# A change to a kernel

A Trainium2 kernel in raw Bass. Each change is traced through the code before it is run; then its result is given, and at the end why.

## The inputs

From the reference program:

~~~python
D_MODEL = 1024
BATCH = 1
SEQ = 512
DEPTH = 1
GRID_W = 64
CTX_LEN = 256
N_Q_HEADS = 8
N_KV_HEADS = 2
HEAD_DIM = 64
GROUP = N_Q_HEADS // N_KV_HEADS
ATTN_DIM = N_Q_HEADS * HEAD_DIM
KV_DIM = N_KV_HEADS * HEAD_DIM
CONV_DIM = D_MODEL - ATTN_DIM
MIX_DIM = ATTN_DIM + CONV_DIM
CONV_K = 3
OFF_K = ATTN_DIM
OFF_V = OFF_K + KV_DIM
OFF_B = OFF_V + KV_DIM
OFF_C = OFF_B + CONV_DIM
OFF_U = OFF_C + CONV_DIM
MIX_IN_DIM = OFF_U + CONV_DIM
D_FF = 2816
N_MOD = 9
ROPE_THETA = 10000.0
Q_BLOCK = 128
ATTN_SCALE = HEAD_DIM ** -0.5
EPS = 1e-6
D_MIX = D_MODEL
RET_HEADS = 4
RET_WIDTH = D_MIX // 2
RET_DK = RET_WIDTH // RET_HEADS
RET_DV = RET_WIDTH // RET_HEADS
GLA_HEADS = 4
GLA_WIDTH = D_MIX - RET_WIDTH
GLA_DV = GLA_WIDTH // GLA_HEADS
GLA_DK = GLA_DV // 2
GLA_RANK = 16
GLA_GATE_NORM = 16.0
CHUNK = 64
ROPE_BASE = 10000.0
N_KEYS = 128
N_EXPERTS = N_KEYS * N_KEYS
PEER_HEADS = 8
PEER_TOPK = 16
PEER_DQ = 256
PEER_BLOCK = 128
N_MOD_2 = 6
IN_COLS = sum(IN_SIZES)
def setup_inputs(seed=0):
    out = dict(first_inputs(seed))
    for name, value in second_inputs(seed + 1).items():
        if name != "x":
            out[name + "_2"] = value
    return out
def setup_inputs(seed=0):
    import zlib
    import numpy as np
    out = dict(_drawn_inputs(seed))
    spreads = {}
    factors = {'norm_ffn1': 4.836,
     'q_norm': 8.0,
     'k_norm': 8.0,
     'attn_out_norm': 3.888,
     'conv_out_norm': 3.896,
     'norm_ffn2': 5.283,
     'norm1_w_2': 5.11,
     'norm2_w_2': 4.561,
     'gla_gk_bias_f_2': 7.121,
     'gla_gk_bias_b_2': 7.716,
     'norm_f_w_2': 2.837}
    for name, (base, spread) in spreads.items():
        noise = np.random.default_rng([zlib.crc32(name.encode()), seed]).standard_normal(out[name].shape)
        drawn = base * np.exp(spread * noise) if base else spread * noise
        out[name] = __import__('jax').numpy.asarray(drawn.astype(out[name].dtype))
    for name, factor in factors.items():
        out[name] = (out[name] * factor).astype(out[name].dtype)
    return out
~~~

## The kernel

This version passes the check below. Parts that the changes do not touch are left out, as marked.

~~~python
from contextlib import ExitStack
import concourse.bass as bass
import numpy as np
from concourse import mybir
F32 = mybir.dt.float32
F32R = mybir.dt.float32r
U32 = mybir.dt.uint32
I32 = mybir.dt.int32
ALU = mybir.AluOpType
ACT = mybir.ActivationFunctionType
AX_X = mybir.AxisListType.X
ds = bass.ds
P = 128
D = 1024
KD = D // P
T = 512
C = 256
TC = T + C
HALF = TC // 2
FF = 2816
FT = FF // P
EPS = 1e-6
W_RING = 4
TILE = KD * P
SLOT = 4096
# ... lines 26 to 34 stand in the diff
CHUNK = 64
NCH = T // CHUNK
GATE_NORM = 16.0
PEER_H, PEER_K, N_KEYS = 8, 16, 128
SLOTS = PEER_H * PEER_K
RING = 8
CREDIT = 2
UNIT = {}
# ... lines 43 to 49 left out
    UNIT[_name] = _at
# ... lines 51 to 64 left out
TILE_FREE = [0] * W_RING + TILE_END[:-W_RING]
# ... lines 66 to 77 left out
N_BIAS = ADA_TILES + MOD_TILES
CONST = {}
# ... lines 80 to 86 stand in the diff
N_DX, N_DC = 896, 640
N_DIST = T + N_DC
# ... lines 89 to 93 left out
def constants():
    t = np.zeros((P, N_CONST), np.float32)
    def put(name, value):
        at, n = CONST[name]
        t[:, at:at + n] = value
    p = np.arange(P)
    put("ident", np.eye(P))
    put("ones", 1.0)
    put("blk64", (p[:, None] // 64 == p[None, :] // 64) / 64)
    pairs, halves = np.zeros((P, P)), np.zeros((P, P))
    pairs[p[0::2] + 1, p[0::2]], pairs[p[0::2], p[0::2] + 1] = -1.0, 1.0
    halves[p[:64] + 64, p[:64]], halves[p[:64], p[:64] + 64] = -1.0, 1.0
    put("swap_pairs", pairs)
    put("swap_halves", halves)
    for kv in range(KV_HEADS):
        put(f"dup{kv}", p[:, None] == kv * 64 + p[None, :] % 64)
    same = p[:, None] // CHUNK == p[None, :] // CHUNK
    put("causal_f", same & (p[:, None] <= p[None, :]))
    put("causal_b", same & (p[:, None] >= p[None, :]))
    reset = np.ones(TC)
# ... lines 114 to 119 stand in the diff
        put(f"mean{n}", 1.0 / n)
    tok, rope = np.arange(T), []
    for name, dim, place in (("pairs", HD, (p % 64) // 2), ("halves", 128, p % 64)):
        n = dim // 4
        inv = (np.float32(10000.0) ** (-np.arange(n, dtype=np.float32) / n)).astype(np.float32)
        ang = np.concatenate([(tok // 64).astype(np.float32)[:, None] * inv,
                              (tok % 64).astype(np.float32)[:, None] * inv], 1).T
# ... lines 127 to 132 stand in the diff
            return ctx.enter_context(nc.sbuf_tensor(name, [parts, cols], dt))
        def sb_split(name, cols):
# ... lines 135 to 138 left out
        def sem(name):
            return ctx.enter_context(nc.semaphore(name))
        acc = pb("acc", [P, 4, 512])
        mod_ps = pb("mod_ps", [P, 512])
        sums = pb("sums", [P, 2, 512])
        misc = pb("misc", [P, 512])
        cst = sb("cst", N_CONST)
# ... lines 146 to 148 left out
        modw = sb("modw", 2 * TILE)
        arena, arena_parts = sb_split("arena", 17148)
        vec = sb("vec", 256)
        cond = sb("cond", 32)
        mods = sb("mods", 2 * N_BIAS)
# ... lines 154 to 157 left out
        tmp = sb("tmp", TC)
        rows1, rows2 = tmp[:, 0:P], tmp[:, P:2 * P]
        logs = tmp
# ... lines 161 to 167 stand in the diff
        def v_(name, j=0, n=1):
            at = ROWS[name][0] + j
            return vec[:, at:at + n]
        ident, ones = c_("ident"), c_("ones")
# ... lines 172 to 176 left out
        hi512r, lo512r = (hid_parts[:, KD * TC * i:KD * TC * i + KD * T].rearrange("p (j t) -> p j t", j=KD) for i in range(2))
# ... lines 178 to 184 stand in the diff
        hgate = halfg[:, :].rearrange("p (n k c) -> p n k c", n=2, k=KD)
        sq = squares[:, :].rearrange("p (s t) -> p s t", s=2)
        def ar(at, *shape):
            n = int(np.prod(shape))
            v = arena[:, at:at + n]
            if len(shape) == 2:
                return v.rearrange("p (a b) -> p a b", a=shape[0])
            if len(shape) == 3:
                return v.rearrange("p (a b c) -> p a b c", a=shape[0], b=shape[1])
            return v
        def hi(at, *shape):
            n = int(np.prod(shape))
            v = hid[:, at:at + n]
            if len(shape) == 2:
                return v.rearrange("p (a b) -> p a b", a=shape[0])
# ... lines 200 to 207 stand in the diff
        sg = squares[:, 0:1024].rearrange("p (s t) -> p s t", s=2)
        qT, kT = ar(0, 4, T), ar(2048, TC)
        kdup, vtok = ar(2816, 2, TC), ar(4352, 6, P)
# ... lines 211 to 221 left out
        DX, DC = hi(3072, 2, N_DX), hi(4864, 2, N_DC)
# ... lines 223 to 246 left out
        stage = [pm(1232 + 16 * i, 16).bitcast(U32) for i in range(2)]
# ... lines 248 to 250 left out
        tok_loaded, tok2_loaded = sem("tok_loaded"), sem("tok2_loaded")
        const_loaded, vec_loaded = sem("const_loaded"), sem("vec_loaded")
        dist_loaded, keys_loaded = sem("dist_loaded"), sem("keys_loaded")
        w_loaded = [sem(f"w_loaded{i}") for i in range(W_RING)]
# ... lines 255 to 264 stand in the diff
        sq_ready, sq_used, rstd_ready = sem("sq_ready"), sem("sq_used"), sem("rstd_ready")
        h_scaled, h_ready, x1_ready = sem("h_scaled"), sem("h_ready"), sem("x1_ready")
        silu_ready = sem("silu_ready")
        dve_step, act_step = sem("dve_step"), sem("act_step")
        normed = sem("normed")
        copied = sem("copied")
        negmax_ready, exp_ready, prob_ready = sem("negmax_ready"), sem("exp_ready"), sem("prob_ready")
        probT_ready, probT_act, probT_dve = sem("probT_ready"), sem("probT_act"), sem("probT_dve")
        o_ready, o_copied = sem("o_ready"), sem("o_copied")
        mods_ready, conv_ready = sem("mods_ready"), sem("conv_ready")
        pairs_loaded, halves_loaded = sem("pairs_loaded"), sem("halves_loaded")
        decay_abs, decay_exp, la_ready, ln_ready = sem("decay_abs"), sem("decay_exp"), sem("la_ready"), sem("ln_ready")
        dist_arg, dist_exp, dist_done = sem("dist_arg"), sem("dist_exp"), sem("dist_done")
        gla_arg, gla_exp, gla_kd, gla_qk = sem("gla_arg"), sem("gla_exp"), sem("gla_kd"), sem("gla_qk")
        gla_states, gla_o = sem("gla_states"), sem("gla_o")
        rowsrc_ready, tile_read, tile_done = sem("rowsrc_ready"), sem("tile_read"), sem("tile_done")
        down_loaded = [sem(f"down_loaded{i}") for i in range(RING)]
        up_loaded = [sem(f"up_loaded{i}") for i in range(RING)]
# ... lines 283 to 292 left out
        def pairs(eng, steps, body, first=0):
            for s in range(first):
                body(s // 2, s % 2)
            if steps // 2 > first // 2:
                with eng.Fori(first // 2, steps // 2) as i:
                    for p in range(2):
                        body(i, p)
            if steps % 2:
                body(steps // 2, 0)
        def emptied(eng, u):
            eng.wait_ge(acc_free[u % 2], u // 2 + CREDIT)
        @block.tensor
        def _(pe):
            n = Tally()
            for p in range(2):
                pe.sem_inc(acc_free[p], 1)
# ... lines 309 to 311 left out
            def product(o, w, x, k, last):
                return nc.tensor.matmul(o, w, x, start=(k == 0), stop=(k == last))
            def stat(tiles, t, weights):
                for j in range(tiles):
# ... lines 316 to 321 left out
                    else:
                        for hf in range(2):
                            mm = product(sums[:, hf, 0:HALF], weights, sq[:, s, hf * HALF:(hf + 1) * HALF], j, tiles - 1)
# ... lines 325 to 336 stand in the diff
                nc.tensor.matmul(o, wh, low, start=False, stop=False)
                return nc.tensor.matmul(o, wl, high, start=False, stop=last)
# ... lines 339 to 349 left out
            nc.tensor.transpose(misc[:, 0:N_ROWS], rows1[0:N_ROWS, :], ident[0:N_ROWS, 0:N_ROWS])
            nc.tensor.transpose(misc[:, 128:128 + N_BIAS], rows2[0:N_BIAS, :],
# ... lines 352 to 368 stand in the diff
                        b = 2 * (u0 % 2)
                        pe.wait_ge(acc_free[u0 % 2], i * halves + (u0 // 2 + 1))
                        for m in range(2):
                            s = s0 + 2 * sub + m
                            if hf == 0:
                                pe.wait_ge(w_ready, i * 4 + (s + 1))
                            for k in range(KD):
                                if isinstance(i, int) and q == 0 and m == 0:
                                    pe.wait_ge(h_ready, h_before + k + 1)
# ... lines 378 to 394 stand in the diff
                    for hf in range(halves):
                        u0 = base + p * halves + hf
                        b = 2 * (u0 % 2)
                        pe.wait_ge(acc_free[u0 % 2], i * halves + (u0 // 2 + 1))
                        for f in range(FT):
# ... lines 400 to 411 stand in the diff
                for hf in range(halves):
                    for i, k in enumerate(order):
                        if arriving and hf == 0:
# ... lines 415 to 492 left out
            stat(4, T, c_("mean512"))
            for t in range(KD):
# ... lines 495 to 501 stand in the diff
                to_features(UNIT["tokens2"] + r, tok2[:, r, :])
            stat(KD, T, c_("mean1024"))
            stat(KD, TC, c_("mean1024"))
# ... lines 505 to 564 left out
            for d in range(2):
                base = UNIT[f"gla{d}"]
# ... lines 567 to 593 left out
                def gla_out(h):
                    emptied(pe, base + 5 + h)
                    for r in range(4):
                        nc.tensor.matmul(banks[h][:, r * P:(r + 1) * P], gv[:, r, h * P:(h + 1) * P],
                                         gP[:, h % 2, r * P:(r + 1) * P], start=(d == 0 and r == 0), stop=False,
                                         skip_group_check=True)
# ... lines 600 to 666 left out
                    nc.tensor.matmul(acc[:, b + hf, :], c_("zero"), cst[:, 0:512], start=True, stop=False, skip_group_check=True)
# ... lines 668 to 677 left out
                    mm = nc.tensor.matmul(acc[:, b + hf, :], c_("zero"), cst[:, 0:512], start=False, stop=True, skip_group_check=True)
                mm.then_inc(tile_done, 1)
        @block.scalar
        def _(act):
# ... lines 682 to 693 left out
            def halves(o):
# ... lines 695 to 709 left out
            def shift(norm, high, low, tile, t, stage):
                act.wait_ge(mods_ready, stage)
# ... lines 712 to 721 left out
            def ahead(s):
                s += W_RING
                if s < N_TILES:
# ... lines 725 to 762 stand in the diff
            for name in ("q_norm", "k_norm"):
                for hf in range(2):
                    at = ROWS[name][0]
                    act.dma_start(rows1[at:at + 1, hf * 64:(hf + 1) * 64], a[name]).then_inc(vec_loaded, 16)
            act.dma_start(rows2[0:ADA_TILES, :], flat(a["b_ada"]).rearrange("(r q) -> r q", q=P)).then_inc(vec_loaded, 16)
            act.dma_start(rows2[ADA_TILES:N_BIAS, :], flat(a["b_mod_2"]).rearrange("(r q) -> r q", q=P)).then_inc(vec_loaded, 16)
            act.dma_start(dec[:, 0:4], a["ret_decay_f_2"].to_broadcast([P, 4])).then_inc(vec_loaded, 16)
            act.dma_start(dec[:, 4:8], a["ret_decay_b_2"].to_broadcast([P, 4])).then_inc(vec_loaded, 16)
# ... lines 771 to 776 stand in the diff
                run(x_[:, :, r * P:(r + 1) * P], wide(b).rearrange("p (j t) -> p j t", j=KD), ACT.Copy).then_inc(acc_free[u % 2], 1)
            act.wait_ge(vec_ready, 1)
            for blk, pair in enumerate((("c", "c_ctx"), ("c_2", "c_ctx_2"))):
                for w, name in enumerate(pair):
                    run(cnd[:, blk, :, w], v_(name, 0, KD), ACT.Silu).then_inc(cond_ready, 1)
# ... lines 782 to 785 left out
            run(dec[:, 16:24], dec[:, 8:16], ACT.Exp, scale=-1.0).then_inc(decay_exp, 1)
# ... lines 787 to 797 stand in the diff
            def take(name, t, o, func=ACT.Copy, cols=T):
# ... lines 799 to 831 left out
            for step in range(32 + 4):
# ... lines 833 to 847 left out
                if step >= 7 and (step - 7) % 4 == 0 or step == 35:
# ... lines 849 to 851 left out
                    run(mixT[rows, h // 2, :], misc[rows, :], ACT.Copy).then_inc(o_copied, 1)
# ... lines 853 to 862 left out
            def behind(name):
                s = TILE_OF[name]
                for j in range(KD - W_RING):
                    ahead(s + j)
# ... lines 867 to 873 stand in the diff
                emptied(act, UNIT["tokens2"])
                emptied(act, UNIT["tokens2"] + 1)
# ... lines 876 to 939 left out
            for d in range(2):
                base = UNIT[f"gla{d}"]
# ... lines 942 to 1012 left out
            for t in range(4):
                first = t * PEER_H
# ... lines 1015 to 1021 left out
        def _(dve):
# ... lines 1023 to 1031 left out
            def free(ins, u):
                ins.then_inc(acc_free[u % 2], 1)
            def wide(b, cols=1024):
                return acc[:, b:b + 2, :].rearrange("p a n -> p (a n)")[:, 0:cols]
            def halves(o):
# ... lines 1037 to 1040 left out
            def scale(norm, high, low, part, t, tile):
                kinds = ((0, 0, T), (1, T, TC))[:1 if t == T else 2]
                for j in range(KD + 1):
                    if j < KD:
                        for c, lo, up_to in kinds:
                            ins = V.scalar_tensor_tensor(low[:, j, lo:up_to], x_[:, j, lo:up_to], gain[:, norm, j, c:c + 1], rstd[:, lo:up_to],
                                                         ALU.mult, ALU.mult)
                        ins.then_inc(h_scaled, 1)
                    if j >= 1:
                        dve.wait_ge(h_high, 8 * norm + j)
                        for c, lo, up_to in kinds:
                            ins = V.scalar_tensor_tensor(part[:, j - 1, lo:up_to], low[:, j - 1, lo:up_to],
                                                         mod[:, tile + j - 1, c:c + 1], high[:, j - 1, lo:up_to], ALU.add, ALU.subtract)
                        ins.then_inc(h_ready, 1)
            def low_of(part, y, high, j, count):
# ... lines 1056 to 1065 stand in the diff
                for norm, name, tile in gain_of:
                    ins = V.scalar_tensor_tensor(gain[:, norm], mod[:, tile:tile + KD, :], 1.0,
                                                 v_(name, 0, KD).unsqueeze(2).to_broadcast([P, KD, 2]), ALU.add, ALU.mult)
                for ffn, tile in half_of:
# ... lines 1070 to 1108 stand in the diff
                        u0 = base + p * sides + hf
                        dve.wait_ge(acc_ready, i * 2 * sides + (u0 + 1))
                        at, b = 0, 2 * (u0 % 2)
                        parts = [(0, 0, T)] if sides == 1 else [(0, 0, HALF)] if hf == 0 else [(0, HALF, T), (1, T, TC)]
                        for kind, lo, hi_ in parts:
                            x1 = resid[:, ds(i * 2 * TC + (p * TC + lo), hi_ - lo)]
                            ins = V.scalar_tensor_tensor(x1, acc[:, b, at:at + hi_ - lo],
                                                         halfg[:, ds(i * 4 + (16 * ffn + 2 * p + kind), 1)], x1,
# ... lines 1117 to 1124 stand in the diff
                b = unit(u)
                free(V.tensor_copy(x_[:, :, r * P:(r + 1) * P], wide(b).rearrange("p (j t) -> p j t", j=KD)), u)
            dve.wait_ge(vec_turned, 1)
            V.tensor_copy(vec[:, 0:N_ROWS], misc[:, 0:N_ROWS])
            V.tensor_copy(vec[:, 128:128 + N_BIAS], misc[:, 128:128 + N_BIAS]).then_inc(vec_ready, 1)
# ... lines 1130 to 1135 stand in the diff
            dve.wait_ge(decay_exp, 1)
            z, s_, s2, series, least = (dec[:, 16 + 8 * i:24 + 8 * i] for i in range(5))
            link(V.tensor_scalar(s2, z, 2.0, None, ALU.add))
# ... lines 1139 to 1142 left out
            for odd in range(17, 1, -2):
                link(V.scalar_tensor_tensor(series, series, 1.0 / odd, s2, ALU.add, ALU.mult))
            link(V.scalar_tensor_tensor(series, series, 1.0, s_, ALU.add, ALU.mult))
            link(V.tensor_scalar(least, dec[:, 0:8], 0.0, None, ALU.min))
# ... lines 1147 to 1156 stand in the diff
            b = unit(u)
            free(V.tensor_copy(halves(sq[:, 0, :]), acc[:, b:b + 2, 0:HALF]), u)
# ... lines 1159 to 1165 left out
            for t in range(5):
                width, dst = (T, qT[:, t, :]) if t < 4 else (TC, kT)
# ... lines 1168 to 1193 left out
            for step in range(32 + 3):
# ... lines 1195 to 1206 left out
                if step >= 3:
# ... lines 1208 to 1211 left out
                    V.tensor_copy(probT[:, (u // 4) % 2, 3:6, (u % 4) * P:(u % 4 + 1) * P],
                                  sums[:, 1, 0:HALF].rearrange("p (r n) -> p r n", r=3)).then_inc(probT_dve, 1)
# ... lines 1214 to 1218 left out
            def gated_residual(name, gate_tile):
                for j in range(KD):
                    u = UNIT[name] + j
                    b = unit(u)
                    free(V.scalar_tensor_tensor(x_[:, j, 0:T], acc[:, b, :], mod[:, gate_tile + j, 0:1], x_[:, j, 0:T],
                                                ALU.mult, ALU.add), u)
# ... lines 1225 to 1231 stand in the diff
            for r in range(2):
# ... lines 1233 to 1261 left out
            def distances(h):
                x1 = DX[:, h % 2, :]
# ... lines 1264 to 1293 left out
            for d in range(2):
                base = UNIT[f"gla{d}"]
# ... lines 1296 to 1300 left out
                else:
                    link(ins)
                    for pr in range(2):
                        G4 = chunks(gG[:, pr, 0:T])
                        ins = V.tensor_tensor(chunks(gE[:, pr, 0:T]), G4[:, :, CHUNK - 1:CHUNK].to_broadcast([P, NCH, CHUNK]), G4, ALU.subtract)
                    link(ins)
                    for pr in range(2):
                        ins = V.tensor_tensor(gE[:, pr, 0:T], gE[:, pr, 0:T], la[:, d, pr, 0:T], ALU.add)
# ... lines 1309 to 1313 left out
                    V.scalar_tensor_tensor(gqz[:, h, :], gq[:, h // 2, :], c_("head_rows")[:, h % 2:h % 2 + 1], e[:, h // 2, 0:T],
                                           ALU.mult, ALU.mult).then_inc(gla_qk, 1)
# ... lines 1316 to 1319 left out
                for pr in range(2):
                    if d == 0:
                        G4 = chunks(gG[:, pr, 0:T])
                        V.tensor_tensor(chunks(gE[:, pr, 0:T]), G4[:, :, CHUNK - 1:CHUNK].to_broadcast([P, NCH, CHUNK]), G4, ALU.subtract)
                        ins = V.tensor_tensor(gE[:, pr, T:TC], gG[:, pr, TC - 1:TC].to_broadcast([P, C]), gG[:, pr, T:TC], ALU.subtract)
                    else:
                        ins = V.tensor_tensor(gE[:, pr, :], gG[:, pr, :], la[:, d, pr, :], ALU.subtract)
# ... lines 1327 to 1336 left out
                for pr in range(2):
                    u = base + 3 + pr
                    b = unit(u)
                    for i in range(NCH - 1):
                        c = order[i]
                        ins = V.scalar_tensor_tensor(gS[:, pr, order[i + 1], :], gS[:, pr, c, :], gla_decay[:, pr, c:c + 1],
# ... lines 1343 to 1379 left out
            def topk(i):
                done = [0]
                def step(ins):
                    done[0] += 1
                    ins.then_inc(topk_step, 1)
                    dve.wait_ge(topk_step, i * TOPK_STEPS + done[0])
                    dve.sem_inc(dve_go, 1)
# ... lines 1387 to 1415 left out
                for m in range(2):
                    half = pick[:, 16 * m:16 * m + 16, :]
                    ins = V.tensor_tensor(half, half, key_no[:, 16 * m:16 * m + 16].unsqueeze(1).to_broadcast([P, 16, 16]), ALU.mult)
# ... lines 1419 to 1434 left out
            def weights(i):
# ... lines 1436 to 1507 left out
        def _(sp):
            sp.sem_inc(tile_read, CREDIT)
            def features(w):
                return w.rearrange("(k p) n -> p k n", p=P)
            def tile_load(s, w, col, cols=P, free=None):
                if free is None:
                    free = TILE_FREE[s]
# ... lines 1515 to 1521 left out
            def ffn_in(name, w, halves):
                s0 = TILE_OF[name]
                def step(i):
                    for f in range(2):
                        for m in range(2):
                            s = s0 + 2 * f + m
                            free = TILE_FREE[s] if isinstance(i, int) else i * 2 * halves + (UNIT[name] + (f - 1) * halves)
                            tile_load(s, w, i * 256 + (f * P + m * FF), free=free)
                step(0)
                with sp.Fori(1, FT // 2) as i:
                    step(i)
            def ffn_out(name, w, units):
                def step(i, p):
                    it = i * 2 + p
                    if isinstance(i, int):
                        sp.wait_ge(acc_ready, UNIT[name])
                    else:
                        sp.wait_ge(acc_ready, it * units + (UNIT[name] - units))
                    for m in range(2):
                        f = slice(11 * m, 11 * m + 11)
                        sp.dma_start(Wf[:, p, f, :], w.rearrange("(f p) n -> p f n", p=P)[:, f, ds(it * P, P)]).then_inc(f_loaded[p], 16)
                pairs(sp, 8, step, first=2)
            for r in range(4):
                sp.dma_start(tok[:, r, :], a["x"][0][r * P:(r + 1) * P, :]).then_inc(tok_loaded, 16)
            for r in range(2):
                sp.dma_start(tok[:, 4 + r, :], a["ctx"][0][r * P:(r + 1) * P, :]).then_inc(tok_loaded, 16)
            for name in ("c", "c_ctx", "norm_ffn1", "norm_mix", "attn_out_norm", "conv_out_norm", "norm_ffn2",
                         "final_norm", "c_2", "c_ctx_2", "norm1_w_2", "norm2_w_2", "norm_f_w_2",
# ... lines 1550 to 1559 stand in the diff
            sp.wait_ge(acc_ready, UNIT["rope_q"])
            sp.dma_start(hid[:, 0:2 * T], a["rope"][:, 0:2 * T]).then_inc(pairs_loaded, 16)
            stage_load("mix_out", a["w_mix_out"][0])
            sp.wait_ge(acc_ready, UNIT["ffn2_in"])
            for r in range(2):
                sp.dma_start(tok2[:, r, :], a["ctx_2"][0][r * P:(r + 1) * P, :]).then_inc(tok2_loaded, 16)
# ... lines 1566 to 1568 left out
            sp.wait_ge(acc_ready, UNIT["rope_r"])
            sp.dma_start(hid[:, 1152:1152 + 2 * T], a["rope"][:, 2 * T:4 * T]).then_inc(halves_loaded, 16)
            sp.dma_start(dist, a["dist"]).then_inc(dist_loaded, 16)
            stage_load("w_out", a["w_out_2"][0])
            sp.wait_ge(acc_ready, UNIT["w_out"] + 1)
# ... lines 1574 to 1577 left out
            for t in range(4):
                sp.wait_ge(fin_ready, t + 1)
                sp.dma_start(out[0][t * P:(t + 1) * P, :], fin).then_inc(out_stored, 16)
            sp.wait_ge(out_stored, 4 * 16)
def kernel(**inputs):
    import concourse.bacc as bacc
# ... lines 1584 to 1590 stand in the diff
    out = nc.dram_tensor("out", (1, T, D), F32, kind="ExternalOutput").ap()
# ... lines 1592 to 1594 left out
~~~

## The check

Each version is built for the chip and then run in the instruction-level simulator with its race detector on. The run must end, and the outputs must be finite and agree with the reference within bounds. A version can fail by a data race, a semaphore race, a deadlock, NaN or inf, wrong values, a read of memory that it has not written, or a refusal by the build. The simulator fills memory that was never written with NaN and refuses most reads of bytes that still belong to an earlier tile.

## Change 1, to the kernel above

~~~diff
--- before.py
+++ after.py
@@ -26,9 +26,13 @@
 FIRST_MODS = 2 * KD
 ADA_TILES = 9 * KD
 MOD_TILES = 6 * KD
-ADA_LATER, MOD_PER_SLOT = ADA_TILES - FIRST_MODS, (5, 4)
-MOD_LOOPS = ((0, 2, 2), (2, 5, 1))
-N_LATER = ADA_LATER + MOD_TILES
+MOD_COLS = 4 * P
+ADA_GROUPS, MOD_GROUPS = ADA_TILES * P // MOD_COLS, MOD_TILES * P // MOD_COLS
+N_GROUPS = ADA_GROUPS + MOD_GROUPS
+FIRST_GROUPS = FIRST_MODS * P // MOD_COLS
+FIRST_HALVES = 2 * FIRST_GROUPS
+ADA_STEPS = (ADA_GROUPS - FIRST_GROUPS) // 2
+OUT_HALVES = FIRST_HALVES + 2 * FT
 HEADS, KV_HEADS, HD = 8, 2, 64
 RET_SCALE = 128 ** -0.5
 GLA_SCALE = 64 ** -0.5
@@ -80,7 +84,7 @@
 _at = 0
 for _name, _n in (("ident", P), ("ones", P), ("blk64", P), ("swap_pairs", P), ("swap_halves", P),
                   ("dup0", P), ("dup1", P), ("causal_f", P), ("causal_b", P), ("chunk_reset", TC),
-                  ("head_rows", 2), ("iota16", 16), ("eps", 1), ("zero", P), ("mean1024", P), ("mean512", P), ("mean128", P)):
+                  ("head_rows", 2), ("sel", 2), ("iota16", 16), ("eps", 1), ("zero", P), ("mean1024", P), ("mean512", P), ("mean128", P)):
     CONST[_name] = (_at, _n)
     _at += _n
 N_CONST = _at
@@ -114,6 +118,7 @@
     reset[0:T:CHUNK], reset[T] = 0.0, 0.0
     put("chunk_reset", reset[None, :])
     put("head_rows", np.stack([p < 64, p >= 64], 1) * GLA_SCALE)
+    put("sel", np.stack([p % 32 == 0, p % 32 == 1], 1))
     put("iota16", np.arange(16)[None, :])
     put("eps", EPS)
     for n in (1024, 512, 128):
@@ -127,6 +132,12 @@
         rope += [np.cos(ang)[place], np.sin(ang)[place]]
     dist = np.arange(N_DIST)[None, :] - 384 - p[:, None]
     return {"const": t, "dist": dist.astype(np.float32), "rope": np.concatenate(rope, 1).astype(np.float32)}
+def grouped(inputs):
+    out = {}
+    for name in ("w_ada", "w_mod_2"):
+        w = np.asarray(inputs[name])
+        out[name] = w.reshape(KD, P, -1, MOD_COLS).transpose(2, 1, 0, 3).reshape(-1, P, KD * MOD_COLS)
+    return out
 def build(nc, a, out):
     with ExitStack() as ctx:
         def sb(name, cols, dt=F32, parts=P):
@@ -161,7 +172,7 @@
         dec = sb("dec", 80)
         gkup = sb("gkup", 2 * 256, parts=32)
         small = sb("small", 24)
-        partials = sb("partials", 2 * 2 * P)
+        modrows = sb("modrows", MOD_COLS)
         def c_(name, parts=P):
             at, n = CONST[name]
             return cst[0:parts, at:at + n]
@@ -178,7 +189,7 @@
         Wlor, Whir = (wring_parts[:, SLOT * i:SLOT * (i + 1)].rearrange("p (s k n) -> p s k n", s=W_RING, k=KD) for i in range(2))
         mix_hir, mixTr, y_hir, yTr = (arena_parts[:, at:at + KD * T].rearrange("p (j t) -> p j t", j=KD) for at in (0, 11272, 4096, 0))
         Wf = wring[:, :].rearrange("p (s n) -> p s n", s=2)[:, :, 0:FT * P].rearrange("p s (f n) -> p s f n", f=FT)
-        Mw = modw[:, 0:2048].rearrange("p (s k n) -> p s k n", s=2, k=KD)
+        Mw = modw[:, 0:2048].rearrange("p (k n) -> p k n", k=4)
         cnd = cond[:, :].rearrange("p (b k c) -> p b k c", b=2, k=KD)
         mod = mods[:, :].rearrange("p (t c) -> p t c", c=2)
         gain = gains[:, :].rearrange("p (n k c) -> p n k c", n=5, k=KD)
@@ -200,8 +211,7 @@
             if len(shape) == 3:
                 return v.rearrange("p (a b c) -> p a b c", a=shape[0], b=shape[1])
             return v
-        Mfirst = [hi(2048 * i, KD, 256) for i in range(6)] + [ar(6144 + 2048 * i, KD, 256) for i in range(2)]
-        partial = partials[:, :].rearrange("p (s c n) -> p s c n", s=2, c=2)
+        Mfirst = [hi(2048 * i, 4, MOD_COLS) for i in range(6)] + [ar(6144 + 2048 * i, 4, MOD_COLS) for i in range(2)]
         tok = ar(0, 6, D)
         tok2 = ar(11264, 2, D)
         ff768, ff512 = ar(0, FT, TC), ar(0, FT, T)
@@ -255,10 +265,10 @@
         w_high, w_ready = sem("w_high"), sem("w_ready")
         f_loaded = [sem(f"f_loaded{i}") for i in range(2)]
         h_high, y_high, y_ready = sem("h_high"), sem("y_high"), sem("y_ready")
-        mod_loaded = [sem(f"mod_loaded{i}") for i in range(2)]
-        first_loaded = [sem(f"first_loaded{i}") for i in range(8)]
-        first_used, mod_step, pool_go = sem("first_used"), sem("mod_step"), sem("pool_go")
-        partial_ready, partial_used = sem("partial_ready"), sem("partial_used")
+        mod_loaded = sem("mod_loaded")
+        first_loaded = [sem(f"first_loaded{i}") for i in range(FIRST_HALVES)]
+        pool_go = sem("pool_go")
+        mod_half_done, modrows_ready, mod_turned = sem("mod_half_done"), sem("modrows_ready"), sem("mod_turned")
         acc_ready = sem("acc_ready")
         acc_free = [sem(f"acc_free{i}") for i in range(2)]
         rows_zeroed, vec_turned, vec_ready, cond_ready = sem("rows_zeroed"), sem("vec_turned"), sem("vec_ready"), sem("cond_ready")
@@ -325,12 +335,26 @@
                     mm.then_inc(sq_used, 1)
                     n.sq += 1
                 n.job += 1
-            def mod_sum(p, m, column, conds=2):
-                pe.wait_ge(partial_ready, m + 1)
-                n_cols = 2 // conds
-                for c in range(conds):
-                    mm = nc.tensor.matmul(mod_ps[:, ds(column + c, n_cols)], partial[:, p, c, :], ones[:, 0:n_cols], start=True, stop=True)
-                mm.then_inc(partial_used, 1)
+            def mod_half(o, weights, blk, half):
+                for j in range(4):
+                    mm = nc.tensor.matmul(o[32 * j:32 * j + 2, :], cnd[:, blk, 4 * half + j, :], weights[:, j, :],
+                                          start=(half == 0), stop=(half == 1), skip_group_check=True)
+                mm.then_inc(mod_half_done, 1)
+            def mod_turn(group):
+                pe.wait_ge(modrows_ready, group + 1)
+                for t in range(4):
+                    mm = nc.tensor.matmul(mod_ps[:, ds(group * 8 + 2 * t, 2)], modrows[:, t * P:(t + 1) * P], c_("sel"), start=True, stop=True)
+                mm.then_inc(mod_turned, 1)
+            def mod_later(half, group, blk, landed, first=False, stage=0):
+                if stage:
+                    pe.wait_ge(mods_ready, stage)
+                if half == 0:
+                    if first:
+                        pe.wait_ge(modrows_ready, group)
+                    else:
+                        mod_turn(group - 1)
+                pe.wait_ge(mod_loaded, landed)
+                mod_half(misc, Mw, blk, half)
             def split_product(o, s, k, cols, high, low, first, last):
                 wh, wl = Whir[:, s, k, 0:cols], Wlor[:, s, k, 0:cols]
                 nc.tensor.matmul(o, wh, high, start=first, stop=False)
@@ -352,17 +376,22 @@
                                 ident[0:N_BIAS, 0:N_BIAS]).then_inc(vec_turned, 1)
             stat(KD, TC, c_("mean1024"))
             pe.wait_ge(cond_ready, 4)
-            for i in range(8):
-                pe.wait_ge(first_loaded[i], 16)
-                for t in range(2):
-                    for k in range(KD):
-                        mm = product(mod_ps[:, 4 * i + 2 * t:4 * i + 2 * t + 2], Mfirst[i][:, k, t * P:(t + 1) * P], cnd[:, 0, k, :], k, KD - 1)
-                mm.then_inc(first_used, 1)
-            def ffn_in(name, width, halves, first, per, count, h_before):
+            emptied(pe, UNIT["tokens"] + 4)
+            emptied(pe, UNIT["tokens"] + 5)
+            for bank in (misc[:, :], *(acc[:, g, :] for g in range(FIRST_GROUPS))):
+                nc.tensor.matmul(bank, c_("zero"), cst[:, 0:512], start=True, stop=True)
+            for group in range(FIRST_GROUPS):
+                for half in range(2):
+                    pe.wait_ge(first_loaded[2 * group + half], 16)
+                    mod_half(acc[:, group, :], Mfirst[2 * group + half], 0, half)
+                if group:
+                    mod_turn(group - 1)
+            mod_turn(FIRST_GROUPS - 1)
+            def ffn_in(name, width, halves, h_before, mods=False):
                 units = 2 * halves
                 high, low = (hi768r, lo768r) if halves == 2 else (hi512r, lo512r)
                 base, s0 = UNIT[name], TILE_OF[name]
-                def step(i, odd, conds):
+                def step(i, blk):
                     for q in range(units):
                         sub, hf = q // halves, q % halves
                         u0 = base + q
@@ -378,17 +407,17 @@
                                 at = slice(hf * width, (hf + 1) * width)
                                 mm = split_product(acc[:, b + m, 0:width], s % W_RING, k, P, high[:, k, at], low[:, k, at], k == 0, k == KD - 1)
                         mm.then_inc(acc_ready, 1)
-                        for tile in range(q * per // units, (q + 1) * per // units):
-                            m = i * per + (first + tile)
-                            mod_sum((first + tile + odd * per) % 2, m, m * 2 + 2 * FIRST_MODS, conds)
-                step(0, 0, 2)
-                for start, stop, conds in MOD_LOOPS:
-                    with pe.Fori(start, stop) as j:
-                        for odd in (1, 2):
-                            step(j * 2 + odd, odd, conds)
-                for m in range(first + 11 * per, first + count):
-                    mod_sum(m % 2, m, m * 2 + 2 * FIRST_MODS, 1)
-            def ffn_out(name, width, halves, ff, uses):
+                        if mods:
+                            mod_later(q % 2, i * 2 + (FIRST_GROUPS + q // 2), blk, i * 64 + 16 * (q + 1), isinstance(i, int) and q == 0, 1 if isinstance(i, int) else 0)
+                step(0, 0)
+                if mods:
+                    for start, stop, blk in ((1, ADA_STEPS, 0), (ADA_STEPS, FT // 2, 1)):
+                        with pe.Fori(start, stop) as i:
+                            step(i, blk)
+                else:
+                    with pe.Fori(1, FT // 2) as i:
+                        step(i, 0)
+            def ffn_out(name, width, halves, ff, uses, mods=False):
                 base = UNIT[name]
                 def step(i, p):
                     pe.wait_ge(f_loaded[p], i * 32 + (uses * 128 + 32))
@@ -400,12 +429,15 @@
                             mm = product(acc[:, b, 0:width], Wf[:, p, f, :],
                                          ff[:, f, hf * width:(hf + 1) * width], f, FT - 1)
                         mm.then_inc(acc_ready, 1)
+                    if mods:
+                        mod_later(p, i + OUT_HALVES // 2, 1, i * 32 + 16 * (2 * FT + p + 1), stage=2 if isinstance(i, int) else 0)
                 emptied(pe, base - 1)
                 emptied(pe, base - 2)
-                pairs(pe, 8, step)
-            ffn_in("ffn1_in", HALF, 2, 0, MOD_PER_SLOT[0], ADA_LATER, 0)
-            ffn_out("ffn1_out", HALF, 2, ff768, 0)
+                pairs(pe, 8, step, first=2 * mods)
+            ffn_in("ffn1_in", HALF, 2, 0, mods=True)
+            ffn_out("ffn1_out", HALF, 2, ff768, 0, mods=True)
             stat(KD, TC, c_("mean1024"))
+            mod_turn(N_GROUPS - 1)
             def feature_tile(u, s, high, low, width=T, halves=1, cols=P, arriving=None, order=range(KD)):
                 b = begin(u)
                 pe.wait_ge(w_ready, s + 1)
@@ -495,7 +527,7 @@
                 feature_tile(UNIT["mix_out"] + t, TILE_OF["mix_out"] + t, mix_hir, mixTr,
                              arriving=(y_ready, 0) if t == 0 else None, order=(4, 5, 6, 7, 0, 1, 2, 3))
             stat(KD, T, c_("mean1024"))
-            ffn_in("ffn2_in", T, 1, ADA_LATER, MOD_PER_SLOT[1], MOD_TILES, 16)
+            ffn_in("ffn2_in", T, 1, 16)
             ffn_out("ffn2_out", T, 1, ff512, 1)
             pe.wait_ge(tok2_loaded, 32)
             for r in range(2):
@@ -725,38 +757,41 @@
                     high_part(s)
             def high_of(dst, src, j):
                 run(dst[:, j, :], src[:, j, :], ACT.Copy).then_inc(y_high, 1)
-            def mod_load(p, m, ahead_in):
-                w, number0 = ahead_in
-                act.wait_ge(partial_ready, m + 1)
-                act.dma_start(Mw[:, p, :, :], w.rearrange("(k p) n -> p k n", p=P)[:, :, ds(m * P + (2 - number0) * P, P)]
-                              ).then_inc(mod_loaded[p], 16)
-            def silus(name, width, halves, first, per, count):
+            def mod_load(w, group, half, done):
+                if done is not None:
+                    act.wait_ge(mod_half_done, done)
+                act.dma_start(Mw, w.rearrange("g p (h k n) -> g p h k n", h=2, k=4)[ds(group, 1), :, half, :, :].rearrange("g p k n -> (g p) k n")
+                              ).then_inc(mod_loaded, 16)
+            def silus(name, width, halves, mods=False):
                 base, s0, units = UNIT[name], TILE_OF[name], 2 * halves
-                def source(m):
-                    return (a["w_ada"][0], -FIRST_MODS) if m + 2 < ADA_LATER else (a["w_mod_2"][0], ADA_LATER)
-                def step(i, odd):
+                def step(i, w=None):
                     for q in range(units):
-                        for tile in range(q * per // units, (q + 1) * per // units):
-                            m = i * per + (first + tile)
-                            if not isinstance(m, int):
-                                mod_load((first + tile + odd * per) % 2, m, source(first))
-                            elif m + 2 < N_LATER:
-                                mod_load(m % 2, m, source(m))
                         u0 = base + q
                         act.wait_ge(acc_ready, i * units + (u0 + 1))
                         run(sg[:, u0 % 2, 0:width], acc[:, 2 * (u0 % 2), 0:width], ACT.Silu).then_inc(silu_ready, 1)
                         if q % halves == halves - 1 and not (isinstance(i, int) and i == FT // 2 - 1):
                             for m in range(2):
                                 high_part(s0 + W_RING + 2 * (q // halves) + m, i)
-                step(0, 0)
-                with act.Fori(0, 4) as j:
-                    for odd in (1, 2):
-                        step(j * 2 + odd, odd)
-                for i in (9, 10):
-                    step(i, i)
-                for m in range(first + 11 * per, first + count):
-                    if m + 2 < N_LATER:
-                        mod_load(m % 2, m, source(m))
+                        if mods:
+                            group, source = i * 2 + (FIRST_GROUPS + (q + 1) // 2), w
+                            if isinstance(i, int):
+                                source = a["w_ada"] if group < ADA_GROUPS else a["w_mod_2"]
+                            if source is a["w_mod_2"]:
+                                group = group - ADA_GROUPS
+                            mod_load(source, group, (q + 1) % 2, i * units + (FIRST_HALVES + q + 1))
+                if not mods:
+                    step(0)
+                    with act.Fori(1, FT // 2 - 1) as i:
+                        step(i)
+                    step(FT // 2 - 1)
+                    return
+                step(0)
+                with act.Fori(1, ADA_STEPS - 1) as i:
+                    step(i, a["w_ada"])
+                step(ADA_STEPS - 1)
+                with act.Fori(ADA_STEPS, FT // 2 - 1) as i:
+                    step(i, a["w_mod_2"])
+                step(FT // 2 - 1)
             act.dma_start(cst[:, :], a["const"]).then_inc(const_loaded, 16)
             at, rows = ROWS["conv_w"]
             act.dma_start(rows1[at:at + rows, :], a["conv_w"].rearrange("l k (j q) -> (l k j) q", q=P)).then_inc(vec_loaded, 16)
@@ -771,6 +806,7 @@
             act.wait_ge(rows_zeroed, 1)
             act.dma_start(gkup[0:16, 0:256], a["gla_gk_up_f_2"][0]).then_inc(vec_loaded, 16)
             act.dma_start(gkup[16:32, 256:512], a["gla_gk_up_b_2"][0]).then_inc(vec_loaded, 16)
+            mod_load(a["w_ada"], FIRST_GROUPS, 0, None)
             for r in range(1, 6, 2):
                 u = UNIT["tokens"] + r
                 b = unit(u)
@@ -787,11 +823,13 @@
             for s in range(W_RING):
                 high_part(s)
             shift(0, hi768r, lo768, 0, TC, 1)
-            silus("ffn1_in", HALF, 2, 0, MOD_PER_SLOT[0], ADA_LATER)
+            silus("ffn1_in", HALF, 2, mods=True)
             def updated(name, j, units):
                 for q in range(units):
                     emptied(act, UNIT[name] + units * j + q)
                 return x_[:, j, :] if units == 2 else x_[:, j, 0:T]
+            for half in range(OUT_HALVES + 1, 2 * N_GROUPS):
+                mod_load(a["w_mod_2"], half // 2 - ADA_GROUPS, half % 2, half)
             s0 = TILE_OF["mix_in"]
             stat(KD, TC, lambda j: updated("ffn1_out", j, 2), meanwhile=range(s0, s0 + W_RING))
             shift(1, hi768r, lo768, 3 * KD, TC, 2)
@@ -867,7 +905,7 @@
                 stat(KD, T, lambda j: updated(name, j, 1), meanwhile=range(s + KD, s + KD + W_RING))
             behind("mix_out")
             shift(2, hi512r, lo512, 6 * KD, T, 2)
-            silus("ffn2_in", T, 1, ADA_LATER, MOD_PER_SLOT[1], MOD_TILES)
+            silus("ffn2_in", T, 1)
             stat(KD, T, lambda j: updated("ffn2_out", j, 1))
             def renormed(j):
                 act.wait_ge(x1_ready, j + 1)
@@ -1056,10 +1094,7 @@
                 dve.wait_ge(y_high, count)
                 V.tensor_tensor(part[:, j, :], y[:, j, :], high[:, j, :], ALU.subtract).then_inc(y_ready, 1)
             def modulation(stage, first, last, gain_of, half_of):
-                if stage == 1:
-                    dve.wait_ge(first_used, 8)
-                else:
-                    dve.wait_ge(partial_used, CREDIT + last - FIRST_MODS)
+                dve.wait_ge(mod_turned, last // 4)
                 link(V.tensor_tensor(mod[:, first:last, :],
                                      mod_ps[:, 2 * first:2 * last].rearrange("p (t c) -> p t c", c=2),
                                      vec[:, 128 + first:128 + last].unsqueeze(2).to_broadcast([P, last - first, 2]), ALU.add))
@@ -1070,39 +1105,24 @@
                     ins = V.tensor_scalar(hgate[:, ffn], mod[:, tile:tile + KD, :], 0.5, None, ALU.mult)
                 ins.then_inc(mods_ready, 1)
                 dve.wait_ge(mods_ready, stage)
-            def mod_products(p, m, uses, blk, conds=2):
-                dve.wait_ge(partial_used, m + 1)
-                dve.wait_ge(mod_loaded[p], uses * 16)
-                for k in range(KD):
-                    if k:
-                        dve.wait_ge(mod_step, m * (KD - 1) + k)
-                    for c in range(conds):
-                        sum_, w, x1 = partial[:, p, c, :], Mw[:, p, k, :], cnd[:, blk, k, c:c + 1]
-                        if k == 0:
-                            ins = V.tensor_scalar(sum_, w, x1, None, ALU.mult)
-                        else:
-                            ins = V.scalar_tensor_tensor(sum_, w, x1, sum_, ALU.mult, ALU.add)
-                    ins.then_inc(mod_step if k < KD - 1 else partial_ready, 1)
-            def swiglu(name, width, sides, done, blk, first, per, count):
+            def mod_rows(source, group):
+                dve.wait_ge(mod_half_done, group * 2 + 2)
+                V.tensor_copy(modrows[:, :], source).then_inc(modrows_ready, 1)
+            def swiglu(name, width, sides, done, mods=False):
                 units, base = 2 * sides, UNIT[name]
-                def step(j, odd, conds):
+                def step(i):
                     for q in range(units):
-                        u0 = base + odd * units + q
+                        u0 = base + q
                         sub, hf = q // sides, q % sides
-                        for tile in range(q * per // units, (q + 1) * per // units):
-                            n0 = odd * per + first + tile
-                            mod_products(n0 % 2, j * (2 * per) + n0, j * per + (n0 // 2 + 1), blk, conds)
-                        dve.wait_ge(silu_ready, j * 2 * units + (done + odd * units + q + 1))
-                        free(V.tensor_tensor(arena[:, ds(j * 4 * width * sides + ((2 * odd + sub) * sides + hf) * width, width)],
+                        dve.wait_ge(silu_ready, i * units + (done + q + 1))
+                        free(V.tensor_tensor(arena[:, ds(i * 2 * width * sides + (sub * sides + hf) * width, width)],
                                              sg[:, u0 % 2, 0:width], acc[:, 2 * (u0 % 2) + 1, 0:width], ALU.mult), u0)
-                step(0, 0, 2)
-                for start, stop, conds in MOD_LOOPS:
-                    with dve.Fori(start, stop) as j:
-                        for odd in (1, 2):
-                            step(j, odd, conds)
-                for m in range(first + 11 * per, first + count):
-                    mod_products(m % 2, m, m // 2 + 1, blk, 1)
-            def residual(name, sides, ffn):
+                        if mods and q % 2 == 1:
+                            mod_rows(misc[:, :], i * 2 + (FIRST_GROUPS + q // 2))
+                step(0)
+                with dve.Fori(1, FT // 2) as i:
+                    step(i)
+            def residual(name, sides, ffn, mods=False):
                 base = UNIT[name]
                 def step(i, p):
                     for hf in range(sides):
@@ -1117,8 +1137,9 @@
                                                          ALU.mult, ALU.add)
                             at += hi_ - lo
                         free(ins, u0)
+                    if mods and p == 1:
+                        mod_rows(misc[:, :], i + OUT_HALVES // 2)
                 pairs(dve, KD, step)
-            dve.sem_inc(partial_used, CREDIT)
             V.memset(gkup[:, :], 0.0).then_inc(rows_zeroed, 1)
             for r in range(0, 6, 2):
                 u = UNIT["tokens"] + r
@@ -1130,6 +1151,10 @@
             dve.wait_ge(vec_ready, 1)
             dve.wait_ge(vec_loaded, 16 * N_VEC_DMAS)
             V.scalar_tensor_tensor(dec[:, 8:16], dec[:, 0:8], -1.0, dec[:, 0:8], ALU.mult, ALU.max).then_inc(decay_abs, 1)
+            for group in range(FIRST_GROUPS):
+                if group:
+                    dve.wait_ge(mod_turned, group)
+                mod_rows(acc[:, group, :], group)
             stat()
             modulation(1, 0, FIRST_MODS, [(0, "norm_ffn1", KD)], [])
             scale(0, hi768r, lo768, lo768r, TC, 0)
@@ -1147,10 +1172,10 @@
             link(V.scalar_tensor_tensor(dec[:, 8:16], series, -2.0, least, ALU.mult, ALU.add))
             V.tensor_scalar(dec[:, 16:20], dec[:, 12:16], -1.0, None, ALU.mult)
             link(V.tensor_scalar(dec[:, 20:24], dec[:, 12:16], 640.0 + P, None, ALU.mult))
-            swiglu("ffn1_in", HALF, 2, 0, 0, 0, MOD_PER_SLOT[0], ADA_LATER)
+            swiglu("ffn1_in", HALF, 2, 0, mods=True)
             modulation(2, FIRST_MODS, ADA_TILES, [(1, "norm_mix", 4 * KD), (2, "norm_ffn2", 7 * KD)],
                        [(0, 2 * KD), (1, 8 * KD)])
-            residual("ffn1_out", 2, 0)
+            residual("ffn1_out", 2, 0, mods=True)
             stat()
             scale(1, hi768r, lo768, lo768r, TC, 3 * KD)
             u = UNIT["v"]
@@ -1225,7 +1250,7 @@
             gated_residual("mix_out", 5 * KD)
             stat()
             scale(2, hi512r, lo512, lo512r, T, 6 * KD)
-            swiglu("ffn2_in", T, 1, 44, 1, ADA_LATER, MOD_PER_SLOT[1], MOD_TILES)
+            swiglu("ffn2_in", T, 1, 44)
             blk2 = ADA_TILES
             modulation(3, blk2, N_BIAS, [(3, "norm1_w_2", blk2 + KD), (4, "norm2_w_2", blk2 + 4 * KD)], [])
             residual("ffn2_out", 1, 1)
@@ -1550,10 +1575,9 @@
                          "gla_gk_bias_f_2", "gla_gk_bias_b_2"):
                 at, rows = ROWS[name]
                 sp.dma_start(rows1[at:at + rows, :], flat(a[name]).rearrange("(r q) -> r q", q=P)).then_inc(vec_loaded, 16)
-            for i in range(8):
-                sp.dma_start(Mfirst[i], features(a["w_ada"][0])[:, :, i * 256:(i + 1) * 256]).then_inc(first_loaded[i], 16)
-            for m in range(2):
-                sp.dma_start(Mw[:, m, :, :], features(a["w_ada"][0])[:, :, ds((FIRST_MODS + m) * P, P)]).then_inc(mod_loaded[m], 16)
+            for half in range(FIRST_HALVES):
+                sp.dma_start(Mfirst[half], a["w_ada"][half // 2].rearrange("p (h k n) -> p h k n", h=2, k=4)[:, half % 2, :, :]
+                             ).then_inc(first_loaded[half], 16)
             ffn_in("ffn1_in", a["w_ffn1_in"][0], 2)
             ffn_out("ffn1_out", a["w_ffn1_out"][0], 2)
             stage_load("mix_in", a["w_mix_in"][0])
@@ -1584,7 +1608,7 @@
     from concourse.bass_utils import run_bass_kernel_spmd
     nc = bacc.Bacc("TRN2", target_bir_lowering=False, num_devices=1)
     arrays, aps = {}, {}
-    for name, value in {**inputs, **constants()}.items():
+    for name, value in {**inputs, **constants(), **grouped(inputs)}.items():
         value = np.ascontiguousarray(value)
         arrays[f"in_{name}"] = value
         aps[name] = nc.dram_tensor(f"in_{name}", value.shape, mybir.dt.from_np(value.dtype), kind="ExternalInput").ap()
~~~

### Trace

1. Hunks in order.
   - Constants: MOD_COLS=512, ADA_GROUPS=18, MOD_GROUPS=12, N_GROUPS=30, FIRST_GROUPS=4, FIRST_HALVES=8, ADA_STEPS=7, OUT_HALVES=52.
   - `cst` gains `sel`; `grouped` re-lays `w_ada` and `w_mod_2` on the host.
   - `partials` (512 columns) becomes `modrows` (512); `Mw` and `Mfirst` become [128,4,512] views.
   - Semaphores: `mod_half_done`, `modrows_ready`, `mod_turned` and one `mod_loaded` replace the old set.
   - PE: `mod_half`, `mod_turn`, `mod_later`, zeroing of `misc` and four acc banks, new loops in `ffn_in` and `ffn_out`.
   - ACT: `mod_load`, `silus`, seven loads after ffn1_in. DVE: `mod_rows` in the prologue, `swiglu` and `residual`. SP: eight first loads.

2. Host layout. `w.reshape(KD, P, -1, MOD_COLS).transpose(2, 1, 0, 3)` gives (18,128,8,512), stored as (18,128,4096); the other gives 12 groups. `(h k n)` with h=2, k=4 makes row tile 4h+k, and `mod_half` uses `cnd[:, blk, 4 * half + j, :]` with `weights[:, j, :]`, the same index. The key order `{**inputs, **constants(), **grouped(inputs)}` makes the new arrays win. Merging (g p) with g of size 1 has matching strides. `Mfirst` pieces hold 4*512=2048 columns, as 8*256 did. `Mw` fills 2048 of `modw`'s 2*1024 columns. SBUF growth is two columns.

3. Matmul arithmetic. For each j, stationary [128,2] and moving [128,512] write partitions 32j and 32j+1. Quadrant j sums k=j and k=4+j. `sel` selects p%32==0 or 1, so `mod_turn` adds the four quadrants and transposes. Output column group*8+2t is tile 4*group+t, matching `mod_ps[:, 2 * first:2 * last]`; group 29 ends at column 240.
   Is an output start at partition 96 legal? The Trainium skill (TensorE) puts the column tile at 0/32/64/96 from where the output starts; all four tiles span all rows. Its PSUM page allows different column tiles in one bank and clears written-bits per bank and quadrant, so `start=(half == 0)` in one quadrant leaves the other three alone. Every operand is F32.

4. Are partitions 2..31 of a quadrant defined when `V.tensor_copy(modrows[:, :], source)` reads all 128? Each bank gets `nc.tensor.matmul(bank, c_("zero"), cst[:, 0:512], start=True, stop=True)` first. For `misc`, the earlier reads into `vec` end in `vec_ready`, which precedes ACT's `cond_ready`, and PE waits for 4 of those. For acc, the two `emptied` waits cover both bank pairs. Later first matmuls clear bits, not data, so the zeros survive, and multiplied by `sel` zeros they contribute zero.

5. Prologue. Group 0 halves wait for their own `first_loaded`; count becomes 2; DVE waits for 2 and copies bank 0. PE runs group 1 in bank 1, then `mod_turn(0)` waits `modrows_ready`≥1. DVE waits `mod_turned`≥1 before overwriting `modrows`. The last, `mod_turn(3)`, waits for 4 copies, so ffn1_in's first acc write comes after all four DVE reads.
   Could DVE's new place before `stat()` block PE's earlier stat? DVE's `stat()` takes no tile source, while ACT's takes one and posts the squares; DVE's body is left out, but nothing printed makes PE's sum wait on it. The removed `first_used` guard is replaced by `dve.wait_ge(mod_turned, last // 4)`=4, which is later than every read of `Mfirst`, so the rewriting of hid by `scale` is covered.

6. `Mw` reuse. Number the halves L=2*group+half. The first ACT load, L=8, has no predecessor in `Mw`; PE's first `landed` is 16. At step i, unit q, PE does L=8+4i+q with landed 64i+16(q+1). ACT then loads L+1 once `mod_half_done` reaches 4i+8+q+1, i.e. after half L.
   i=0,q=3: group 6 half 0, done 12. i=6,q=3: group 12+4+2=18, subtract 18, `w_mod_2` group 0, done 36. i=7,q=0: group 18 half 1, index 0. i=10,q=3: group 26 half 0, done 52. The remaining loads are 53..59, each waiting on its own number. In ffn1_out, L=52 needs 16*45, and loads 8..52 are 45. Final is 832=52*16. Each load is issued only after its predecessor was consumed, so increments of two loads never mix on `mod_loaded`.

7. Group and condition split. Step 0 and Fori(1,7) with blk 0 cover groups 4..17; Fori(7,11) with blk 1 covers 18..25; ffn1_out covers 26..29 with blk 1. All 30 are turned, the last after the stat.

8. `misc` and `modrows` ordering. Half 0 of g runs `mod_turn(g-1)`, which waits `modrows_ready`≥g: DVE has left `misc`. DVE's copy of g waits 2g+2 halves; PE matmuls complete in order, so `mod_turn(g-1)` has read `modrows`. Group 4 uses `first=True` because turn 3 is already done, waiting for 4 copies. ffn1_out: `mod_rows` at p==1 waits 2(i+26)+2, which is 54 at i=0 and 60 at i=3.

9. `mod_ps` bank sharing. Does DVE's `modulation(1)` read while PE turns group 4? PE's step-0 halves wait `mods_ready`≥1. For `modulation(2)`, turn 24 precedes half 51, and DVE waited 52 halves before copying group 25; turn 25 waits `mods_ready`≥2 in the peeled i=0 bodies from `first=2 * mods`. Stage 3 waits 30 turns, with none after. Each read is fenced on both sides.

10. Deadlock test at one unit. PE posts `acc_ready` before `mod_later`. ACT does silu and the high parts, whose SP loads need only units already posted (q=3: the four units of step i), then waits for the half. PE's half needs a load issued one unit earlier and, on even q, DVE's copy from q-1. DVE frees its unit before waiting for that half. No cycle. In ffn1_out PE needs ACT only for loads, and ACT issues 53..59 before its stat.

11. Changed signatures. ffn2 gets h_before 16, `done`=44 with units 2, and `first=0`. The arena offset i*2*width*sides equals the old pair formula. Step 10 alone skips high parts; peeled step 6 keeps them.

12. The riskiest access is DVE's whole-bank read of `misc` between PE's quadrant writes, closed by `pe.wait_ge(modrows_ready, group + 1)` and `mod_half_done`. Nothing printed fails. What remains is the builder's treatment of the partition-96 output, which the chip rules permit. The forecast is a pass.

Verdict before the run: it passes the check (chance of passing: 82 in 100).

### Result

The version passed the check. It also gave the right result on a Trainium2 chip.

## Why change 1 passed

A near version failed with a data race:

~~~text
RaceCondition: Single-core race (core 0)
WRITE(modrows) without proper synchronization with prior op READ(modrows) which is PE instruction #88, but this WRITE is only synchronized with PE instructions through #87.
Prior Instruction I-169 :  PE Matmult wait:S[modrows_ready]>=1 out=[dt.float32@mod_ps_set:[[512, 128], [1, 2]]] in=[dt.float32@cst_set+1922:[[2453, 128], [1, 2]], dt.float32@modrows_set:[[512, 128], [1, 128]]] start_tensor_calc=True stop_tensor_calc=True tile_size=(128, 128) tile_position=(0, 0) 
[cut]
~~~

From that version to this one (the hunks that bear on the fault; 4 others are left out):

~~~diff
--- before.py
+++ after.py
@@ -1152,4 +1153,6 @@
             V.scalar_tensor_tensor(dec[:, 8:16], dec[:, 0:8], -1.0, dec[:, 0:8], ALU.mult, ALU.max).then_inc(decay_abs, 1)
             for group in range(FIRST_GROUPS):
+                if group:
+                    dve.wait_ge(mod_turned, group)
                 mod_rows(acc[:, group, :], group)
             stat()
~~~

The place most easily broken is the prologue's single `modrows` tile. For groups 1 to 3 PE issues both halves of a group and only afterwards `mod_turn(group - 1)`, which reads `modrows`. `mod_rows` by itself waits only `mod_half_done` at `group * 2 + 2`, which is 4 for group 1. That value is reached before the four matmuls of `mod_turn(0)`, so it does not order the copy of group 1 behind them. This version adds `if group: dve.wait_ge(mod_turned, group)`, and `mod_turned` is incremented by the turn's last matmul, after its four reads.

The near version lacked that wait. Its message reports a write of `modrows` against a PE read that carries `modrows_ready>=1` and reads `cst_set+1922`, the column of `sel`, and the first 128 columns of `modrows`. That is the first matmul of `mod_turn(0)`, PE #88. The write was ordered only through #87, likely the last matmul of group 1's second half. The writing instruction is cut from the message; by the code it is likely DVE's copy of group 1.

In the later loops no extra wait is needed, because `mod_turn(group - 1)` is issued before that group's first half, by `mod_later` or, for group 4, at the end of the prologue, so the half count covers the read. The rule comes from the code's counts and from the message.

The trace in hindsight. The forecast was right. Step 5 decided it: DVE "waits `mod_turned`≥1 before overwriting `modrows`", the wait whose absence the near run reports. Step 8 closed the loop case with the half count. Step 12 ranked the whole-bank read of `misc` as the riskiest access, while the near version failed on `modrows`. Its open doubt, the output at partition 96, is settled: the build accepted it and the chip gave the right result. Step 5's remark on `stat()` rested on left-out bodies.

To carry over. When one staging tile is copied by one engine and read by another, check that each overwrite waits on a count raised after the last read: a count raised by matmuls issued before that read does not cover it, even if the same count is enough in a loop that issues them in the other order.
